# A change to a kernel

A Trainium2 kernel in raw Bass. Each change is traced through the code before it is run; then its result is given, and at the end why.

## The inputs

From the reference program:

~~~python
D_MODEL = 1024
BATCH = 1
SEQ = 512
DEPTH = 1
GRID_W = 64
D_MIX = D_MODEL
EPS = 1e-6
CONV_W = 256
CONV_K = 3
NA_HEADS = 4
NA_DH = 64
NA_W = NA_HEADS * NA_DH
NA_KH = 8
NA_KW = 16
GDN_HEADS = 4
GDN_DK = 128
GDN_DV = 128
GDN_W = GDN_HEADS * GDN_DV
GDN_CONV_K = 3
GDN_CHUNK = 64
GDN_QKV = 2 * GDN_HEADS * GDN_DK + GDN_W
IN_SPLITS = (CONV_W, CONV_W, CONV_W, NA_W, NA_W, NA_W, GDN_QKV, GDN_W, 2 * GDN_HEADS, 2 * GDN_HEADS)
D_IN = 3 * CONV_W + 3 * NA_W + GDN_QKV + GDN_W + 4 * GDN_HEADS
N_GROUPS = 4
EXPERTS_PER_GROUP = 8
N_EXPERTS = N_GROUPS * EXPERTS_PER_GROUP
TOP_K = 2
D_EXPERT = 512
MOE_BLOCK = 256
CHUNK = 64
GM_BLOCK = 128
GM_GROUP_DIM = 128
GM_WIDTH = D_MODEL
GM_GROUPS = GM_WIDTH // GM_GROUP_DIM
HG_DK = 128
HG_DV = 128
HG_HEADS = D_MODEL // 128
HG_KWIDTH = HG_HEADS * HG_DK
HG_WIDTH = HG_HEADS * HG_DV
HG_CHUNK = 16
D_FF = -((-8 * D_MODEL) // (3 * 256)) * 256
PLE_DIM = 256
ALPHA = (2.0 * DEPTH) ** 0.25
BETA = (8.0 * DEPTH) ** -0.25
def setup_inputs(seed=0):
    out = dict(first_inputs(seed))
    for name, value in second_inputs(seed + 1).items():
        if name != "x":
            out[name + "_2"] = value
    for name, value in third_inputs(seed + 2).items():
        if name != "x":
            out[name + "_3"] = value
    return out
def setup_inputs(seed=0):
    import zlib
    import numpy as np
    out = dict(_drawn_inputs(seed))
    spreads = {}
    factors = {'gdn_norm_w': 2.909,
     'router_group_b': 4.058,
     'router_expert_b': 3.47,
     'post_norm1_3': 8.0,
     'conv_b_3': 2.783,
     'conv_ln_g_3': 2.692,
     'conv_b_out_3': 2.743,
     'lambda_q1_3': 8.0,
     'lambda_k1_3': 6.316,
     'head_norm_3': 3.004,
     'pre_norm2_3': 2.756}
    for name, (base, spread) in spreads.items():
        noise = np.random.default_rng([zlib.crc32(name.encode()), seed]).standard_normal(out[name].shape)
        drawn = base * np.exp(spread * noise) if base else spread * noise
        out[name] = __import__('jax').numpy.asarray(drawn.astype(out[name].dtype))
    for name, factor in factors.items():
        out[name] = (out[name] * factor).astype(out[name].dtype)
    return out
~~~

## The kernel

This version passes the check below. Parts that the changes do not touch are left out, as marked.

~~~python
from contextlib import ExitStack
import concourse.bass as bass
from concourse import mybir
ALU = mybir.AluOpType
ACT = mybir.ActivationFunctionType
AX_X = mybir.AxisListType.X
F32 = mybir.dt.float32
R = mybir.dt.float32r
I32 = mybir.dt.int32
U32 = mybir.dt.uint32
P = 128
T = 512
TT = T // P
D = 1024
KD = D // P
# ... lines 16 to 18 left out
NA_H, NA_DH, GRID, NA_ROWS = 4, 64, 64, 8
# ... lines 20 to 180 left out
        g.also = None
        held[slot], slot = g, (slot + 1) % places
        g.first_tile = tile
        tile += g.tiles
        used += g.tiles == 0 and not g.apart
        g.release = ("tile_ready", tile) if g.tiles else ("partial_ready", used)
# ... lines 187 to 191 left out
def build(nc, w, out):
    L, order = plan(w)
    ctx = ExitStack()
    with ctx:
        sems = {}
        def sem(name):
            if name not in sems:
                sems[name] = ctx.enter_context(nc.semaphore(name))
            return sems[name]
        def signal(name):
            return sem(CHAIN_OF[name][0])
        def seen(name, value):
            chain, base = CHAIN_OF[name]
            return sem(chain), base + value
# ... lines 206 to 234 left out
        small = sb("small", [P, 384])
        bank = [ctx.enter_context(nc.psum_tensor(f"bank{i}", [P, 512], F32)) for i in range(8)]
# ... lines 237 to 239 left out
        def sq(name):
            return square[:, SQ[name], :]
# ... lines 242 to 248 left out
        eps = small[:, 0:1]
# ... lines 250 to 266 left out
                pe.wait_ge(sem("tile_read"), tile - 3)
# ... lines 268 to 280 left out
                    mm.then_inc(sem("tile_ready"), 1)
# ... lines 282 to 287 left out
                mm.then_inc(sem("tile_ready"), 1)
# ... lines 289 to 301 left out
                        mm.then_inc(sem("tile_ready"), 1)
# ... lines 303 to 327 left out
                    slices[-1].free = ("tile_ready", g.first_tile + m + 1)
# ... lines 329 to 341 left out
        def split_high(act, s, high, rhs=None, rhs_high=None):
# ... lines 343 to 349 left out
        def split_low(eng, s, high, rhs=None, rhs_high=None, rhs_low=None):
# ... lines 351 to 359 left out
        def project_begin(pe, slices, high, r_high, r_low, ready, first):
            for i, s in enumerate(slices):
                tile, w_high = s.g.first_tile + s.m, s.shaped(high(s.q % 2))
                pe.wait_ge(sem("split_low"), s.q + 1)
                bank_free(pe, tile)
                for k in range(s.g.kt):
                    if i == 0:
                        pe.wait_ge(*ready(k))
                    out = bank[tile % 4][:]
                    pe.matmul(out, parts(w_high[:, k, :]), parts(r_high(k)), start=(k == 0), stop=False)
                    pe.matmul(out, parts(s.raw()[:, k, :]), parts(r_high(k)), start=False, stop=False)
            for i, s in enumerate(slices):
                tile, w_high = s.g.first_tile + s.m, s.shaped(high(s.q % 2))
                for k in range(s.g.kt):
                    if i == 0:
                        first(k)
                    mm = pe.matmul(bank[tile % 4][:], parts(w_high[:, k, :]), parts(r_low(k)), start=False,
                                   stop=(k == s.g.kt - 1))
                mm.then_inc(sem("tile_ready"), 1)
        def project_split(pe, slices, high, r_high, r_low, first=None, between=None, behind=None, among=None):
# ... lines 380 to 395 left out
                mm.then_inc(sem("tile_ready"), 1)
# ... lines 397 to 412 left out
                        mm.then_inc(sem("tile_ready"), 1)
                if not ends:
                    mm.then_inc(sem(s.free[0]), 1)
        def project_deep_split(pe, slices, high, r_high, r_low, start=True):
            for s in slices:
                g = s.g
                ends = g.tiles > 0 and s.k0 + 2 == g.kt
                pe.wait_ge(sem("split_low"), s.q + 1)
                for m in range(4):
                    if start:
                        bank_free(pe, g.first_tile + m)
                    c = slice(m * P, (m + 1) * P)
                    for k in range(2):
                        t = slice(k * T, (k + 1) * T)
                        mm = three_passes(pe, bank[(g.first_tile + m) % 4][:], s.shaped(high(s.q % 2))[:, k, c],
                                          s.raw()[:, k, c], r_high(s.q % 2)[:, t], r_low(s.q % 2)[:, t],
                                          start and k == 0, ends and k == 1)
                    if ends:
                        mm.then_inc(sem("tile_ready"), 1)
                if not ends:
                    mm.then_inc(sem(s.free[0]), 1)
                start = ends
# ... lines 435 to 438 left out
        def read_tile(eng, tile, first=False):
            eng.wait_ge(sem("tile_ready"), tile + 1)
            if first and tile:
                eng.wait_ge(sem("tile_read"), tile)
            return bank[tile % 4]
        def tiles_of(*gs):
            return [g.first_tile + m for g in gs for m in range(g.tiles)]
        def norm_at(n, what, v):
            shifted = [m for m in NORMS if m in SHIFTED]
            centered = [m for m in NORMS if m in CENTERED]
            rows_ = [m for m in NORMS if m != "n3"]
            among, per = {"squared": (NORMS, KD), "summed": (NORMS, KD), "std": (NORMS, 1), "rstd": (NORMS, 1),
                          "scaled": (rows_, KD), "out": (shifted, KD), "mean": (centered, 1),
                          "centered": (centered, KD)}[what]
            return sem(f"norm_{what}"), among.index(n) * per + v
        def keep_busy(pe, n, b):
            for _ in range(n):
                pe.matmul(bank[b][:], sq("ones"), square[:, 0:4, :].rearrange("p a n -> p (a n)"), start=True, stop=True)
# ... lines 457 to 460 left out
        def norm_sum(pe, n, k, squares):
            pe.wait_ge(*norm_at(n, "squared", k + 1))
            pe.matmul(bank[4][:], sq("mean"), squares(k % 2), start=(k == 0),
                      stop=(k == KD - 1)).then_inc(sem("norm_summed"), 1)
# ... lines 465 to 469 left out
        def norm_pe(pe, n, src, squares, ready=(), mean=True):
# ... lines 471 to 474 left out
        def norm_square(eng, n, k, src, squares):
            if k >= 2:
                eng.wait_ge(*norm_at(n, "summed", k - 1))
            if eng.engine == mybir.EngineType.Activation:
                ins = eng.activation(squares(k % 2), src, ACT.Square)
            else:
                ins = eng.tensor_tensor(squares(k % 2), src, src, ALU.mult)
            ins.then_inc(sem("norm_squared"), 1)
# ... lines 483 to 487 left out
        def norm_act(act, n, src, squares, rstd, e, shift=None, dst=None, ready=(), func=ACT.Identity,
                     high=None, between=None, each=None, squared=False, var=None, also=None, begin=None):
            for s, v in ready:
                act.wait_ge(s, v)
            act.preload_act_table_set("natural_log_exp_and_others")
            for k in range(KD) if not squared else ():
                if n in CENTERED:
                    act.wait_ge(*norm_at(n, "centered", k + 1))
                if each:
                    act.wait_ge(*each(k))
                norm_square(act, n, k, src(k), squares)
            if between:
                between()
            if var is not None:
                act.wait_ge(sem("norm_var"), 1)
            norm_root(act, n, rstd, e, var)
            if begin:
                begin()
            if n in SHIFTED:
                for k in range(KD):
                    act.wait_ge(*norm_at(n, "scaled", k + 1))
                    out = parts(high(k)) if high else dst(k)
                    act.activation(out, dst(k), func, bias=shift(k)).then_inc(sem("norm_out"), 1)
                    if also and k:
                        also(k - 1)
                if also:
                    also(KD - 1)
        def norm_dve(dve, n, src, rstd, gain, dst, xc=None, ready=(), between=None,
                     centre=None, last=None, also=None):
            for s, v in ready:
                dve.wait_ge(s, v)
            if n in CENTERED:
                dve.wait_ge(*norm_at(n, "mean", 1))
                for k in range(KD):
                    if centre:
                        ins = centre(k)
                    else:
                        ins = dve.tensor_tensor(xc(k), src(k), bank[5][:], ALU.subtract)
                    ins.then_inc(sem("norm_centered"), 1)
            if between:
                between()
            dve.wait_ge(*norm_at(n, "rstd", 1))
            if last:
                last()
            for k in range(KD):
                dve.scalar_tensor_tensor(dst(k), xc(k) if n in CENTERED else src(k), gain(k), rstd, ALU.mult,
                                         ALU.mult).then_inc(sem("norm_scaled"), 1)
                if also and k:
                    also(k - 1)
            if also:
                also(KD - 1)
        X = lambda k: x[:, k, :]
        Hn = lambda k: h[:, k, :]
        W = lambda i: A[:, i, :]
        nv = A[:, 10:12, :].rearrange("p a (b n) -> p (a b) n", b=2)
        bias = A[:, 36:44, :].rearrange("p a n -> p (a n)").rearrange("p (h n) -> p h n", h=NA_H)
# ... lines 544 to 547 left out
            act.dma_start(square[:, :, :], w["squares"]).then_inc(sem("squares_in"), 16)
# ... lines 549 to 575 left out
            mm.then_inc(sem("tile_ready"), 1)
# ... lines 577 to 580 left out
            dve.tensor_tensor(heads(t), heads(b[:]), spread(sq("ident"), 4), ALU.mult).then_inc(sem("tile_read"), 1)
            dve.wait_ge(sem("tile_read"), g.first_tile + 1)
# ... lines 583 to 599 left out
            dve.tensor_copy(mod_raw[:, j:j + 4], b[:, 0:4]).then_inc(sem("tile_read"), 1)
            dve.wait_ge(sem("tile_read"), g.first_tile + 1)
# ... lines 602 to 607 left out
            mm.then_inc(sem("tile_ready"), 1)
# ... lines 609 to 624 left out
            act.activation(mod_raw[:, j:j + 4], b[:, 0:4], ACT.Copy).then_inc(sem("tile_read"), 1)
# ... lines 626 to 630 left out
                dve.wait_ge(sem("tile_read"), g.first_tile + 1)
# ... lines 632 to 655 left out
            s.free = ("tile_ready", kv.first_tile + m + 1)
        for s in value_slices:
            s.free = ("tile_ready", kv.first_tile + kv.tiles)
# ... lines 659 to 686 left out
            mm.then_inc(sem("tile_ready"), 1)
            in_project(pe, kv_slices[:1])
            sum_apart_pe(pe, L["ada6"][0])
            pe.wait_ge(sem("tile_read"), g.first_tile + 1)
# ... lines 691 to 704 left out
                mm.then_inc(sem("tile_ready"), 1)
# ... lines 706 to 736 left out
                act.activation(W(12 + j), b[:], ACT.Copy).then_inc(sem("tile_read"), 1)
# ... lines 738 to 743 left out
            act.activation(ab_rows, b[0:16, :], ACT.Copy).then_inc(sem("tile_read"), 1)
            b = read_tile(act, kv.first_tile)
            act.activation(W(8), b[:], ACT.Copy).then_inc(sem("tile_read"), 1)
# ... lines 747 to 751 left out
            act.activation(W(9), b[:], ACT.Copy).then_inc(sem("tile_read"), 1)
# ... lines 753 to 755 left out
                act.activation(nv[:, t, :], b[:, 0:256], ACT.Copy).then_inc(sem("tile_read"), 1)
# ... lines 757 to 765 left out
                act.activation(W(dst), b[:], ACT.Copy).then_inc(sem("tile_read"), 1)
# ... lines 767 to 771 left out
                act.activation(W(24 + j), b[:], ACT.Silu).then_inc(sem("tile_read"), 1)
# ... lines 773 to 797 left out
                dve.wait_ge(sem("tile_read"), tile + 1)
# ... lines 799 to 816 left out
                dve.wait_ge(sem("tile_read"), L["cc_in"][0].first_tile + 4)
# ... lines 818 to 859 left out
            pe.wait_ge(sem("tile_read"), L["xq_in"][0].first_tile + 4)
            scores(0)
            pe.wait_ge(sem("tile_read"), L["z_in"][0].first_tile + 4)
# ... lines 863 to 979 left out
        def gdn_softplus_act(act):
            sp = tmp[:, 32:64]
# ... lines 982 to 1190 left out
        def scan_pe(pe):
            pe.wait_ge(*seen("scan_zero", 2))
            def each(g, i):
# ... lines 1194 to 1295 left out
        def scan_act(act):
            for i in range(GN):
                if i == 1:
                    act.wait_ge(*seen("scan_zero", 2))
                for g in range(2):
# ... lines 1301 to 1303 left out
                    for jj in range(2):
                        j = 2 * g + jj
                        ins = act.activation(v_new[:, j * P:(j + 1) * P], bank[g][:, (2 + jj) * P:(3 + jj) * P], ACT.Copy,
                                             scale=beta_step[:, i, j:j + 1])
# ... lines 1308 to 1361 left out
                act.wait_ge(sem("tile_read"), L["out"][0].first_tile + j + 1)
# ... lines 1363 to 1369 left out
                    .then_inc(sem("tile_read"), 1)
# ... lines 1371 to 1471 left out
        def route_dve(dve):
# ... lines 1473 to 1554 left out
            each = wide[:, 0:768].rearrange("p (s a n) -> p s a n", s=8, a=3)
# ... lines 1556 to 1620 left out
            sp.wait_ge(sem("tile_ready"), L["out"][-1].first_tile + 4)
# ... lines 1622 to 1735 left out
                dve.tensor_scalar(gain_mean(k), sq("mean"), col("final_norm_w", k), None, ALU.mult)
# ... lines 1737 to 1830 left out
        TMP = lambda i: W(44 + i)
# ... lines 1832 to 1840 left out
        def load_weights(sp, gs):
            for g in gs:
                if g.held:
                    name, v = g.held.release
                    sp.wait_ge(sem(name), v)
                if g.also:
                    name, v = g.also
                    sp.wait_ge(sem(name) if isinstance(name, str) else name, v)
                sp.dma_start(ring_tile(g), g.src).then_inc(sem(f"ring_loaded{g.slot}"), 16)
        def block1_pe(pe):
# ... lines 1851 to 1881 left out
        def block1_act(act):
            setup_act(act)
            norm_act(act, "n1", X, n1_sq, n1_r, eps, shift=lambda k: mod[:, k:k + 1], dst=Hn,
                     high=in_x_high, begin=lambda: in_begin_act(act), ready=((sem("x_in"), 16), seen("small_set", 1)))
# ... lines 1886 to 1907 left out
        def block1_dve(dve):
# ... lines 1909 to 1925 left out
            norm_dve(dve, "n1", X, n1_r, lambda k: mod[:, 8 + k:9 + k], Hn, between=modulation,
                     also=lambda k: in_low(dve, k))
# ... lines 1928 to 1969 left out
        def block2_loads(act):
            act.wait_ge(*norm_at("n3", "squared", 1))
# ... lines 1972 to 2026 left out
        def gmlp_dve(dve):
# ... lines 2028 to 2035 left out
                    dve.tensor_tensor(v_tok(t)[:, c], b[:], row2(3)[:, c], ALU.add).then_inc(sem("tile_read"), 1)
# ... lines 2037 to 2062 left out
            dve.wait_ge(sem("tile_read"), L["u2"][-1].first_tile + 4)
# ... lines 2064 to 2077 left out
                dve.wait_ge(sem("tile_read"), tile + 1)
# ... lines 2079 to 2082 left out
            dve.wait_ge(sem("tile_ready"), L["ga2"][-1].first_tile + 4)
            for k in range(KD):
                dve.tensor_copy(parts(Hn(k)), parts(x0_low(k))).then_inc(signal("x0_moved"), 1)
            split_low(dve, fqi_slices[1], fqi_high)
        def gmlp_act(act):
# ... lines 2088 to 2091 left out
                    act.wait_ge(sem("tile_read"), g.first_tile + t + 1)
                    v = v_tok(t)[:, 512 * j:512 * j + 512]
                    act.activation(v, v, ACT.Gelu_apprx_tanh).then_inc(signal("v_gelu"), 1)
            for j, tile in enumerate(tiles_of(*L["u2"])):
                split_high(act, gm_slices[10 + j], gm_high)
                b = read_tile(act, tile, j == 0)
                act.activation(W(8 + j), b[:], ACT.Gelu_apprx_tanh, bias=col("b_in_2", j)).then_inc(sem("tile_read"), 1)
                if j == 2:
                    act.wait_ge(*seen("v_moments", TT))
                    act.activation(v_rstd, moments[:, :, 1], ACT.Sqrt, bias=ln_eps).then_inc(signal("v_std"), 1)
# ... lines 2102 to 2104 left out
            for j, tile in enumerate(tiles_of(*L["wa2"])):
                split_high(act, gm_slices[18 + j], gm_high)
                b = read_tile(act, tile)
                act.activation(W(j), b[:], ACT.Copy).then_inc(sem("tile_read"), 1)
# ... lines 2109 to 2115 left out
                    .then_inc(sem("tile_read"), 1)
# ... lines 2117 to 2142 left out
        def lb_act(act):
            act.wait_ge(*seen("lb_diff", 2))
            act.activation(lb, small[:, 152:160], ACT.Sigmoid).then_inc(signal("lb"), 1)
            act.activation(one_less_lb, small[:, 152:160], ACT.Sigmoid, scale=-1.0).then_inc(signal("lb"), 1)
            act.wait_ge(*seen("lb", 2))
        def hg_in_act(act):
            def log_f(j):
                act.wait_ge(*seen("hg_f", j + 1))
                act.activation(W(16 + j), W(16 + j), ACT.Ln).then_inc(signal("hg_logf"), 1)
            for j, tile in enumerate(tiles_of(*L["f2"])):
# ... lines 2153 to 2155 left out
                act.activation(W(16 + j), b[:], ACT.Sigmoid, bias=col("b_in_2", 24 + j)).then_inc(sem("tile_read"), 1)
# ... lines 2157 to 2159 left out
            for j, tile in enumerate(tiles_of(*L["q2"])):
                split_high(act, fqi_slices[10 + j], fqi_high)
                b = read_tile(act, tile)
                act.activation(W(24 + j), b[:], ACT.Silu, bias=col("b_in_2", 16 + j)).then_inc(sem("tile_read"), 1)
            for s in fqi_slices[18:]:
                split_high(act, s, fqi_high)
        def hg_in_dve(dve):
# ... lines 2167 to 2169 left out
                dve.wait_ge(sem("tile_read"), tile + 1)
# ... lines 2171 to 2182 left out
                    dve.tensor_tensor(i_tok(t)[:, c], b[:], bias_i[:, c], ALU.add).then_inc(sem("tile_read"), 1)
                for s in group[3:]:
                    split_low(dve, s, fqi_high)
            dve.wait_ge(sem("tile_ready"), L["i2"][-1].first_tile + 4)
            for k in range(KD):
                dve.tensor_tensor(X(k), parts(X(k)), parts(Hn(k)), ALU.add).then_inc(signal("x0_whole"), 1)
            dve.wait_ge(*seen("hg_k", KD))
            dve.wait_ge(sem("tile_read"), L["i2"][-1].first_tile + 4)
# ... lines 2191 to 2199 left out
                    mm.then_inc(sem("tile_ready"), 1)
                between(i)
        def wo_mean(pe, k):
            pe.wait_ge(sem("tile_read"), L["wo2"][0].first_tile + k + 1)
            norm_mean(pe, k, X)
        def hg_pe(pe):
            project_split(pe, fq_slices, fqi_high, X, Hn, first=lambda k: pe.wait_ge(*seen("x0_moved", k + 1)))
# ... lines 2207 to 2266 left out
        def hg_dve(dve):
# ... lines 2268 to 2276 left out
            def differences(j):
                dve.wait_ge(*seen("hg_b", 2 * j + 2))
                for i, span in enumerate(SPANS):
                    half = span // 2
# ... lines 2281 to 2289 left out
            def products(j):
# ... lines 2291 to 2294 left out
                for i, span in enumerate(SPANS):
                    half = span // 2
# ... lines 2297 to 2347 left out
                dve.tensor_tensor(W(16 + j), W(16 + j), b[:], ALU.mult).then_inc(sem("tile_read"), 1)
                dve.wait_ge(sem("tile_read"), tile + 1)
# ... lines 2350 to 2357 left out
                dve.scalar_tensor_tensor(X(j), X(j), ALPHA, b[:], ALU.mult, ALU.add).then_inc(sem("tile_read"), 1)
        def hg_act(act):
            def exps_within(j):
                act.wait_ge(*seen("hg_b", 2 * j + 1))
                act.activation(hg_q0(j), hg_b16(j), ACT.Exp).then_inc(signal("hg_exp"), 1)
                act.activation(hg_k0(j), hg_b16(j), ACT.Exp, scale=-1.0).then_inc(signal("hg_exp"), 1)
                act.wait_ge(*seen("hg_b", 2 * j + 2))
                act.activation(hg_start(j), hg_b128(j), ACT.Exp).then_inc(signal("hg_exp"), 1)
                act.activation(decays[:, 4 * j:4 * j + 4], hg_b128(j).rearrange("p (a n) -> p a n", n=P)[:, :, P - 1],
                               ACT.Exp).then_inc(signal("hg_exp"), 1)
            def exps_between(j):
                act.wait_ge(*seen("hg_d", 2 * j + 1))
                act.activation(hg_levels(j), hg_levels(j), ACT.Exp).then_inc(signal("hg_exp"), 1)
                act.wait_ge(*seen("hg_d", 2 * j + 2))
                act.activation(hg_end(j), hg_end(j), ACT.Exp).then_inc(signal("hg_exp"), 1)
            def out_copy(j):
                act.wait_ge(*seen("hg_o", j + 1))
                act.activation(W(24 + j), bank[5][:], ACT.Copy).then_inc(signal("hg_out"), 1)
            exps_within(0)
            exps_between(0)
            for j, tile in enumerate(tiles_of(*L["g2"])):
# ... lines 2379 to 2387 left out
                act.activation(W(16 + j), bank[6][:], ACT.Copy).then_inc(signal("hg_ktok"), 1)
                b = read_tile(act, tile, j == 0)
                act.activation(h[:, j, :], b[:], ACT.Identity, bias=col("b_in_2", 40 + j)).then_inc(sem("tile_read"), 1)
            out_copy(HH - 1)
            def log(j):
                act.wait_ge(*seen("hg_summed", j + 1))
                act.activation(hg_r(j), bank[4 + j % 2][:], ACT.Ln, bias=eps, scale=1.0 / P).then_inc(sem("hg_logged"), 1)
            act.wait_ge(*seen("hg_out", HH))
            act.preload_act_table_set("natural_log_exp_and_others")
            for j in range(HH):
                if j >= 2:
                    act.wait_ge(*seen("hg_summed", j - 1))
                act.activation(hg_square(j), W(24 + j), ACT.Square).then_inc(signal("hg_squared"), 1)
# ... lines 2401 to 2404 left out
            for j in range(HH):
                act.activation(hg_r(j), hg_r(j), ACT.Exp, scale=-0.5).then_inc(signal("hg_std"), 1)
            act.wait_ge(sem("tile_read"), L["g2"][-1].first_tile + 4)
            for j in range(HH):
                act.activation(h[:, j, :], h[:, j, :], ACT.Silu).then_inc(sem("hg_gates"), 1)
            for j, tile in enumerate(tiles_of(*L["gb2"])):
                b = read_tile(act, tile)
                act.activation(W(16 + j), b[:], ACT.Sigmoid, bias=col("b_in_2", 56 + j)).then_inc(sem("tile_read"), 1)
# ... lines 2413 to 2472 left out
        def ffn2_act(act):
            for j, tile in enumerate(tiles_of(*L["pg2"])):
                split_high(act, ffn_slices[j + 2], ffn_high)
                b = read_tile(act, tile, j == 0)
                act.activation(W(22 + j), b[:], ACT.Sigmoid, bias=col("b_ple_gate_2", j)).then_inc(sem("tile_read"), 1)
                act.wait_ge(*seen("x1_split", j + 1))
                act.activation(X(j), X(j), ACT.Identity, bias=col("ln1_b_2", j)).then_inc(sem("x1_shifted"), 1)
                if j == 3:
                    for k in range(2):
                        act.wait_ge(*seen("p_turned", k + 1))
                        act.activation(p_t(k), bank[6 + k][:], ACT.Copy).then_inc(signal("p_ready"), 1)
# ... lines 2484 to 2489 left out
                    act.activation(W(at), b[:], ACT.Silu).then_inc(sem("tile_read"), 1)
# ... lines 2491 to 2498 left out
            for j, s in enumerate(down_slices):
                if j == 1:
                    act.wait_ge(sem("tile_ready"), up_tiles[-1] + 1)
                if j == DEEP2 - 1:
                    act.wait_ge(sem("tile_read"), up_tiles[-1] + 1)
# ... lines 2504 to 2506 left out
                if j == 3:
                    act.wait_ge(*seen("lam_sums", 1))
                    act.activation(lam_sum, lam_sum, ACT.Exp).then_inc(signal("lam_exp"), 1)
# ... lines 2510 to 2513 left out
            dve.scalar_tensor_tensor(X(j), X(j), ALPHA, b[:], ALU.mult, ALU.add).then_inc(sem("tile_read"), 1)
        def down_add(dve, j):
            dve.wait_ge(sem("tile_read"), L["down2"][2 if j < 4 else 5].first_tile + j % 4 + 1)
# ... lines 2517 to 2523 left out
                dve.tensor_tensor(W(22 + j), W(22 + j), b[:], ALU.mult).then_inc(sem("tile_read"), 1)
# ... lines 2525 to 2563 left out
        def block2_pe(pe):
# ... lines 2565 to 2570 left out
        def block2_act(act):
            block2_loads(act)
            n3_ln0_act(act)
            norm_act(act, "ln0", X, TMP, W(46), ln_eps, shift=lambda k: col("ln0_b_2", k), dst=X, var=W(46), high=x0_high,
                     squared=True)
# ... lines 2576 to 2589 left out
        def block2_dve(dve):
            lb_dve(dve)
            step = ordered(dve, "ln0_dve")
            for i in range(4):
                dve.wait_ge(*norm_at("n3", "squared", 2 * i + 2))
# ... lines 2595 to 2597 left out
            def variance():
                dve.wait_ge(*norm_at("n3", "rstd", 1))
# ... lines 2600 to 2602 left out
                dve.wait_ge(*norm_at("ln0", "summed", KD))
                dve.tensor_tensor(W(46), bank[4][:], square3, ALU.mult).then_inc(sem("norm_var"), 1)
            def x0_split(k):
                dve.wait_ge(*norm_at("ln0", "out", k + 1))
# ... lines 2607 to 2614 left out
            def x1_low(k):
                dve.wait_ge(*norm_at("ln1", "out", k + 1))
# ... lines 2617 to 2624 left out
        def block2_sync(sp):
            sp.wait_ge(sem("moe_written"), 1)
# ... lines 2627 to 2629 left out
        gain1, gain2 = small[:, 96:104], small[:, 104:112]
# ... lines 2631 to 2706 left out
        def in3_act(act):
# ... lines 2708 to 2719 left out
            for n, tile in enumerate(rope_tiles):
# ... lines 2721 to 2724 left out
                act.activation(W(14 + n % 2), b[:], ACT.Copy).then_inc(sem("tile_read"), 1)
            for j, g in enumerate(L["v3"]):
                for i in range(3):
                    split_next(32 + 4 * j + i)
                for t in range(TT):
                    b = read_tile(act, g.first_tile + t)
                    act.activation(v3_tok(t)[:, 512 * j:512 * j + 512], b[:], ACT.Copy).then_inc(sem("tile_read"), 1)
# ... lines 2732 to 2750 left out
        def in3_dve(dve):
# ... lines 2752 to 2798 left out
            norm_dve(dve, "conv_ln", lambda k: W(16 + k), conv_r, lambda k: col("conv_ln_g_3", k),
# ... lines 2800 to 2811 left out
        def diff_pe(pe):
            pe.wait_ge(*norm_at("conv_ln", "std", 1))
            pe.wait_ge(*norm_at("conv_ln", "centered", KD))
# ... lines 2815 to 2824 left out
            def turn(u):
# ... lines 2826 to 2829 left out
                for k in range(q + 1):
                    mm = pe.transpose(head(bank[0][:], k), head(probs(u, 0), k), sq("ident"))
# ... lines 2832 to 2857 left out
            def back(q):
# ... lines 2859 to 2861 left out
                for i in range(2):
                    for k in range(4):
                        mm = pe.transpose(head(bank[2 + i][:], k),
                                          att_rows(q)[:, (4 * i + k) * P:(4 * i + k + 1) * P], sq("ident"))
# ... lines 2866 to 2889 left out
        def diff_act(act):
            def exps(u):
# ... lines 2892 to 2896 left out
                for j in range(2):
                    act.activation(probs(u, j)[:, 0:n], bank[4 + 2 * (u % 2) + j][:, 0:n], ACT.Exp,
                                   bias=d_max(u)[:, j:j + 1], scale=SCALE3, accum_out=d_sum(u)[:, j:j + 1])\
                        .then_inc(signal("diff_exp"), 1)
            def copy_t(u):
# ... lines 2902 to 2905 left out
                act.activation(probs_t(u)[:, 0:n], bank[0][:, 0:n], ACT.Copy).then_inc(signal("diff_probs_t"), 1)
            def rows_of(u):
# ... lines 2908 to 2913 left out
                act.activation(att_rows(q)[:, i * P:(i + 1) * P], o, ACT.Copy, scale=r)
                act.activation(bank[2 + u % 2][:, P:2 * P], o, ACT.Square, scale=r, accum_out=d_square(q)[:, i:i + 1])\
                    .then_inc(signal("diff_squared"), 1)
                if i == DIFF_H - 1:
                    act.wait_ge(*seen("diff_squared", u + 1))
                    act.activation(d_square(q), d_square(q), ACT.Ln, bias=eps, scale=1.0 / P)\
                        .then_inc(sem("diff_logged"), 1)
                    act.wait_ge(sem("diff_logged"), q + 1)
                    act.activation(d_square(q), d_square(q), ACT.Exp, scale=-0.5).then_inc(signal("diff_std"), 1)
            act.preload_act_table_set("natural_log_exp_and_others")
            for u in range(len(dunits)):
# ... lines 2925 to 2929 left out
                for k in range(2 * u, min(2 * u + 2, KD)):
                    act.wait_ge(*norm_at("conv_ln", "out", k + 1))
# ... lines 2932 to 2943 left out
        def diff_dve(dve):
# ... lines 2945 to 2957 left out
            def maxes(u):
# ... lines 2959 to 2965 left out
                for j in range(2):
                    ins = dve.tensor_reduce(d_max(u)[:, j:j + 1], bank[4 + 2 * (u % 2) + j][:, 0:n], AX_X, ALU.max,
# ... lines 2968 to 3012 left out
            co_read(KD - 1)
            merge(3)
            norm_rows(TT - 1)
            for i in range(2):
                to_gates(TT - 1, range(4 * i, 4 * i + 4))
                merge(4 + i)
            for n in range(3, 6):
                merged_low(n)
            split_low(dve, coo_slices[9], coo_high)
        ff1_slices = tile_slices(*L["ff1"])
        ff2_slices = deep_slices(*L["ff2"])
        DEEP3 = len(ff2_slices) // 2
        for i in range(2):
            ff2_slices[i].before = ff1_slices[len(ff1_slices) - 2 + i]
        assert ff1_slices[-2].q % 2 == ff2_slices[0].q % 2
        ff2_first = ff2_slices[0].q % 2
        deep_rhs_high = lambda slot: two(44) if slot == ff2_first else in_h(0)
        deep_rhs_low = lambda slot: two(46) if slot == ff2_first else in_h(2)
        ff2_square = lambda j: Hn(4 + j)
        ff1_high = lambda slot: two(40 + 2 * slot)
        ff2_rhs = lambda j: two(2 * (j % DEEP3))
        def out3_pe(pe):
            project_split(pe, wo3_slices, coo_high, lambda k: W(8 + k), W,
                          first=lambda k: pe.wait_ge(sem("merged3_split"), 5 + k // 4),
# ... lines 3037 to 3057 stand in the diff
                act.activation(ff2_square(j), W(32 + j), ACT.Square).then_inc(sem("norm_squared"), 1)
        def out3_act(act):
            for n in range(3, 6):
                merged_high(act, n)
            split_high(act, coo_slices[9], coo_high)
            for j, tile in enumerate(tiles_of(*L["wo3"])):
                if j + 10 < len(coo_slices):
                    split_high(act, coo_slices[j + 10], coo_high)
                b = read_tile(act, tile, j == 0)
                norm_square(act, "post1", j, b[:], TMP)
                act.activation(W(16 + j), b[:], ACT.Copy).then_inc(sem("tile_read"), 1)
            norm_act(act, "post1", lambda k: W(16 + k), TMP, W(46), eps, squared=True)
# ... lines 3070 to 3076 stand in the diff
                split_high(act, ff2_slices[j], ff1_high, ff2_rhs(j), deep_rhs_high)
            for j, tile in enumerate(tiles_of(*L["ff1"])):
                if j + 2 < len(ff1_slices):
                    split_high(act, ff1_slices[j + 2], ff1_high)
                else:
# ... lines 3082 to 3095 stand in the diff
                split_low(dve, s, coo_high)
            dve.wait_ge(sem("tile_read"), L["wo3"][-1].first_tile + 4)
            def x_att(k):
                dve.wait_ge(*norm_at("post1", "scaled", k + 1))
                dve.tensor_tensor(X(k), X(k), W(16 + k), ALU.add).then_inc(signal("x_att"), 1)
            def ff1_first():
                for s in ff1_slices[:2]:
                    split_low(dve, s, ff1_high)
            def h3_low(k):
                dve.wait_ge(*norm_at("pre2", "out", k + 1))
                dve.scalar_tensor_tensor(parts(Hn(k)), Hn(k), mod[:, 24 + k:25 + k], parts(W(32 + k)), ALU.add,
                                         ALU.subtract).then_inc(signal("h3_split"), 1)
            norm_dve(dve, "post1", lambda k: W(16 + k), W(46), lambda k: gain1[:, k:k + 1], lambda k: W(16 + k), also=x_att)
# ... lines 3109 to 3114 stand in the diff
                else:
                    n = j - D_FF3 // P + 2
# ... lines 3117 to 3127 stand in the diff
            diff_pe(pe)
            out3_pe(pe)
        def block3_act(act):
            norm_act(act, "pre1", X, TMP, W(46), eps, shift=lambda k: mod[:, k:k + 1], dst=Hn, squared=True,
                     high=in3_x_high)
            in3_act(act)
            diff_act(act)
            out3_act(act)
        def block3_dve(dve):
            for k in range(KD):
                dve.wait_ge(*norm_at("ln2", "out", k + 1))
                norm_square(dve, "pre1", k, X(k), TMP)
            def in3_first():
                for s in in3_slices[:2]:
                    split_low(dve, s, in3_high)
            def h3_low(k):
                dve.wait_ge(*norm_at("pre1", "out", k + 1))
                dve.scalar_tensor_tensor(parts(Hn(k)), Hn(k), mod[:, k:k + 1], parts(in3_x_high(k)), ALU.add,
                                         ALU.subtract).then_inc(signal("h3_in_split"), 1)
            norm_dve(dve, "pre1", X, W(46), lambda k: mod[:, 8 + k:9 + k], Hn, between=in3_first, also=h3_low)
# ... lines 3148 to 3177 stand in the diff
        @block.sync
        def _(sp):
            for f in sync_program:
                f(sp)
        @block.tensor
        def _(pe):
            for f in tensor_program:
                f(pe)
        @block.scalar
        def _(act):
            for f in scalar_program:
                f(act)
        @block.vector
        def _(dve):
            for f in vector_program:
                f(dve)
        @block.gpsimd
        def _(pool):
            for f in pool_program:
                f(pool)
def squares():
    import numpy as np
    s, c = np.arange(P)[:, None], np.arange(P)[None, :]
    chunk = s // GC == c // GC
    s64, c64 = s % GC, np.arange(GC)[None, :]
# ... lines 3203 to 3209 left out
    m = {
        "ident": s == c, "ones": s >= 0 * c, "mean": (s >= 0 * c) / D,
# ... lines 3212 to 3247 left out
def lay_out(inputs):
# ... lines 3249 to 3260 left out
    arrays["squares"] = squares()
# ... lines 3262 to 3275 left out
~~~

## The check

Each version is built for the chip and then run in the instruction-level simulator with its race detector on. The run must end, and the outputs must be finite and agree with the reference within bounds. A version can fail by a data race, a semaphore race, a deadlock, NaN or inf, wrong values, a read of memory that it has not written, or a refusal by the build. The simulator fills memory that was never written with NaN and refuses most reads of bytes that still belong to an earlier tile.

## Change 1, to the kernel above

~~~diff
--- before.py
+++ after.py
@@ -3037,21 +3037,56 @@
                           behind=lambda k: norm_sum(pe, "post1", k, TMP))
             norm_sum(pe, "post1", KD - 1, TMP)
             norm_pe(pe, "pre2", None, TMP)
-            project_begin(pe, ff1_slices[:2], ff1_high, lambda k: W(32 + k), Hn, lambda k: norm_at("pre2", "out", k + 1),
+            project_begin(pe, ff1_slices[:2], ff1_high, lambda k: W(32 + k), Hn, lambda k: x_turn_pe(pe, k) or norm_at("pre2", "out", k + 1),
                           lambda k: pe.wait_ge(*seen("h3_split", k + 1)))
             project_split(pe, ff1_slices[2:], ff1_high, lambda k: W(32 + k), Hn)
             project_deep_split(pe, ff2_slices[:DEEP3 + 6], ff1_high, deep_rhs_high, deep_rhs_low)
             for k in range(4):
-                norm_sum(pe, "post2", k, lambda i, k=k: ff2_square(k))
-            project_deep_split(pe, ff2_slices[DEEP3 + 6:], ff1_high, deep_rhs_high, deep_rhs_low, False)
+                pe.wait_ge(*norm_at("post2", "squared", k + 1))
+                f_sum_pe(pe, k, ff2_square(k))
+            pe.wait_ge(sem("f_gained"), 4)
+            for t in range(TT):
+                if t == 3:
+                    project_deep_split(pe, ff2_slices[DEEP3 + 6:DEEP3 + 8], ff1_high, deep_rhs_high, deep_rhs_low, False)
+                    pe.wait_ge(sem("f_kept"), 1)
+                for k in range(4):
+                    mm = pe.transpose(bank[5 + t % 3][:, k * P:(k + 1) * P], W(32 + k)[:, t * P:(t + 1) * P], sq("ident"))
+                mm.then_inc(sem("f_turned"), 1)
+            project_deep_split(pe, ff2_slices[DEEP3 + 8:], ff1_high, deep_rhs_high, deep_rhs_low, False)
+            pe.wait_ge(sem("f_kept"), TT)
             for k in range(4, KD):
-                norm_sum(pe, "post2", k, TMP)
+                pe.wait_ge(sem("f_squared"), k - 3)
+                f_sum_pe(pe, k, f_square(k)).then_inc(sem("f_summed"), 1)
+                pe.wait_ge(sem("f_gained"), k + 1)
+                for t in range(TT):
+                    mm = pe.transpose(f_bank(t)[:, (k - 4) * P:(k - 3) * P], W(32 + k)[:, t * P:(t + 1) * P], sq("ident"))
+            mm.then_inc(sem("f_turned"), 1)
+        f_square = lambda k: W(4 + k)
+        f_bank = lambda t: bank[5 + t] if t < 3 else bank[tiles_of(*L["ff2"])[4] % 4]
+        f_mean, f_rstd = small[:, 188:192], small[:, 192:196]
+        def f_sum_pe(pe, k, squares):
+            for t in range(TT):
+                mm = pe.matmul(bank[4][:, KD * t + k:KD * t + k + 1], squares[:, t * P:(t + 1) * P], sq("mean")[:, 0:1],
+                               start=True, stop=True)
+            return mm
+        def x_turn_pe(pe, g):
+            pe.wait_ge(*seen("x_att", 4 * (g // TT) + 4))
+            if g >= 3:
+                pe.wait_ge(sem("x_turn_kept"), g - 2)
+            for k in range(4):
+                mm = pe.transpose(bank[5 + g % 3][:, k * P:(k + 1) * P],
+                                  X(4 * (g // TT) + k)[:, (g % TT) * P:(g % TT + 1) * P], sq("ident"))
+            mm.then_inc(sem("x_turned"), 1)
+        def x_turn_act(act, g):
+            act.wait_ge(sem("x_turned"), g + 1)
+            act.activation(W(28 + g) if g < TT else X(g - TT), bank[5 + g % 3][:], ACT.Copy).then_inc(sem("x_turn_kept"), 1)
         def ff2_out(act, half):
             for j, tile in enumerate(tiles_of(*L["ff2"])[4 * half:4 * half + 4]):
                 b = read_tile(act, tile, half == j == 0)
                 if half:
-                    norm_square(act, "post2", 4 + j, b[:], TMP)
-                act.activation(W(32 + 4 * half + j), b[:], ACT.Copy).then_inc(sem("tile_read"), 1)
+                    act.activation(f_square(4 + j), b[:], ACT.Square).then_inc(sem("f_squared"), 1)
+                else:
+                    act.activation(W(32 + j), b[:], ACT.Copy).then_inc(sem("tile_read"), 1)
         def ff2_squares(act):
             for j, tile in enumerate(tiles_of(*L["ff2"])[:4]):
                 act.wait_ge(sem("tile_read"), tile + 1)
@@ -3070,7 +3105,8 @@
             for s in ff1_slices[:2]:
                 split_high(act, s, ff1_high)
             norm_act(act, "pre2", X, TMP, W(46), eps, shift=lambda k: mod[:, 24 + k:25 + k], dst=Hn,
-                     each=lambda k: seen("x_att", k + 1), high=lambda k: W(32 + k))
+                     each=lambda k: seen("x_att", k + 1), high=lambda k: W(32 + k),
+                     also=lambda g: x_turn_act(act, g))
             def ff2_high(j):
                 if j < DEEP3:
                     act.wait_ge(*seen("ff1_squared", 2 * j + 2))
@@ -3082,14 +3118,23 @@
                     ff2_high(j - D_FF3 // P + 2)
                 act.wait_ge(sem("tile_read"), tile + 1)
                 act.activation(W(j), W(j), ACT.Square).then_inc(signal("ff1_squared"), 1)
+                if 8 <= j < 8 + TT:
+                    act.activation(X(j - 4), W(20 + j), ACT.Copy).then_inc(sem("x_moved"), 1)
             for j in range(2, len(ff2_slices)):
                 ff2_high(j)
                 if j == DEEP3:
                     ff2_out(act, 0)
                 if j == DEEP3 + 1:
                     ff2_squares(act)
+                for t in (0, 1) if j == DEEP3 + 7 else (2,) if j == DEEP3 + 8 else (3,) if j == DEEP3 + 9 else ():
+                    act.wait_ge(sem("f_turned"), t + 1)
+                    act.activation(W(t), bank[5 + t % 3][:], ACT.Copy).then_inc(sem("f_kept"), 1)
+            act.preload_act_table_set("natural_log_exp_and_others")
             ff2_out(act, 1)
-            norm_act(act, "post2", lambda k: W(32 + k), TMP, W(46), eps, squared=True)
+            act.wait_ge(sem("f_mean"), 1)
+            act.activation(f_rstd, f_mean, ACT.Ln, bias=eps).then_inc(sem("f_logged"), 1)
+            act.wait_ge(sem("f_logged"), 1)
+            act.activation(f_rstd, f_rstd, ACT.Exp, scale=-0.5).then_inc(sem("f_rstd"), 1)
         def out3_dve(dve):
             step = ordered(dve, "out3_dve")
             for s in coo_slices[10:]:
@@ -3109,6 +3154,8 @@
             norm_dve(dve, "pre2", X, W(46), lambda k: mod[:, 32 + k:33 + k], Hn, between=ff1_first, also=h3_low)
             for j, tile in enumerate(tiles_of(*L["ff1"])):
                 b = read_tile(dve, tile, j == 0)
+                if j >= 28:
+                    dve.wait_ge(sem("x_moved"), j - 27)
                 dve.tensor_scalar(W(j), b[:], 0.0, None, ALU.max).then_inc(sem("tile_read"), 1)
                 if j + 2 < len(ff1_slices):
                     split_low(dve, ff1_slices[j + 2], ff1_high)
@@ -3117,11 +3164,25 @@
                     split_low(dve, ff2_slices[n], ff1_high, ff2_rhs(n), deep_rhs_high, deep_rhs_low)
             for j in range(2, len(ff2_slices)):
                 split_low(dve, ff2_slices[j], ff1_high, ff2_rhs(j), deep_rhs_high, deep_rhs_low)
-            dve.wait_ge(sem("tile_read"), L["ff2"][-1].first_tile + 4)
-            def x_done(k):
-                dve.wait_ge(*norm_at("post2", "scaled", k + 1))
-                dve.tensor_tensor(X(k), X(k), W(32 + k), ALU.add).then_inc(signal("x_done"), 1)
-            norm_dve(dve, "post2", lambda k: W(32 + k), W(46), lambda k: gain2[:, k:k + 1], lambda k: W(32 + k), also=x_done)
+                if j == DEEP3 + 3:
+                    for k in range(4):
+                        dve.wait_ge(*norm_at("post2", "squared", k + 1))
+                        dve.tensor_scalar(W(32 + k), W(32 + k), gain2[:, k:k + 1], None, ALU.mult)\
+                            .then_inc(sem("f_gained"), 1)
+            for k, tile in enumerate(tiles_of(*L["ff2"])[4:], 4):
+                b = read_tile(dve, tile)
+                dve.tensor_scalar(W(32 + k), b[:], gain2[:, k:k + 1], None, ALU.mult).then_inc(sem("f_gained"), 1)
+            dve.wait_ge(sem("f_summed"), 4)
+            dve.tensor_reduce(f_mean, bank[4][:, 0:TT * KD].rearrange("p (t k) -> p t k", k=KD), AX_X, ALU.add)\
+                .then_inc(sem("f_mean"), 1)
+            dve.wait_ge(sem("f_rstd"), 1)
+            for i in range(2 * TT):
+                t = i % TT
+                if i == TT:
+                    dve.wait_ge(sem("f_turned"), TT + 1)
+                dve.scalar_tensor_tensor(x_turned(i), W(t) if i < TT else f_bank(t)[:], f_rstd[:, t:t + 1], x_turned(i),
+                                         ALU.mult, ALU.add).then_inc(signal("x_done"), 1)
+        x_turned = lambda i: X(4 + i) if i < TT else X(i - TT)
         def block3_pe(pe):
             norm_pe(pe, "pre1", X, TMP)
             in3_pe(pe)
@@ -3148,30 +3209,15 @@
             in3_dve(dve)
             diff_dve(dve)
             out3_dve(dve)
-        def final_pe(pe):
-            keep_busy(pe, 7, 0)
-            for i in range(2 * TT):
-                if i % TT == 0:
-                    pe.wait_ge(*seen("x_done", 4 * (i // TT) + 4))
-                if i >= 4:
-                    pe.wait_ge(sem("final_copied"), i - 3)
-                for k in range(4):
-                    mm = pe.transpose(bank[4 + i % 4][:, k * P:(k + 1) * P],
-                                      X(4 * (i // TT) + k)[:, (i % TT) * P:(i % TT + 1) * P], sq("ident"))
-                mm.then_inc(sem("final_turned"), 1)
-        def final_act(act):
-            for i in range(2 * TT):
-                act.wait_ge(sem("final_turned"), i + 1)
-                act.activation(W(i), bank[4 + i % 4][:], ACT.Copy).then_inc(sem("final_copied"), 1)
         def final_sync(sp):
             for i in range(2 * TT):
-                sp.wait_ge(sem("final_copied"), i + 1)
-                sp.dma_start(out.rearrange("b (t p) (c n) -> t p c (b n)", p=P, c=2)[i % TT][:, i // TT, :], W(i))\
+                sp.wait_ge(*seen("x_done", i + 1))
+                sp.dma_start(out.rearrange("b (t p) (c n) -> t p c (b n)", p=P, c=2)[i % TT][:, i // TT, :], x_turned(i))\
                     .then_inc(sem("stored"), 16)
             sp.wait_ge(sem("stored"), 16 * 2 * TT)
         sync_program = (block1_sync, block2_sync, final_sync)
-        tensor_program = (block1_pe, block2_pe, block3_pe, final_pe)
-        scalar_program = (block1_act, block2_act, block3_act, final_act)
+        tensor_program = (block1_pe, block2_pe, block3_pe)
+        scalar_program = (block1_act, block2_act, block3_act)
         vector_program = (block1_dve, block2_dve, block3_dve)
         pool_program = (block1_pool,)
         block = ctx.enter_context(nc.Block())
~~~

### Trace

1. The hunks, in order.
- `project_begin` for ff1: `ready` becomes `x_turn_pe(pe, k) or norm_at(...)`. It touches banks 5-7, `x_turned` and `x_turn_kept`.
- End of `out3_pe`: `f_sum_pe` writes columns of bank 4; transposes go to banks 5-7 and later to the bank of ff2 tile 4. Semaphores are `f_gained`, `f_turned`, `f_kept`, `f_squared`, `f_summed`.
- Helpers: `f_square` is W(8..11) for k=4..7, and `f_mean`/`f_rstd` are `small[:, 188:196]`.
- `ff2_out`: half 1 only squares, without `tile_read`.
- Scalar: `also=x_turn_act`, four moves W(28..31) to X(4..7), copies to W(0..3), then Ln and Exp.
- Vector: an `x_moved` wait, gains, a reduce, and eight final adds.
- `final_pe` and `final_act` go; `final_sync` stores from `x_turned(i)`.

2. Handshake of `x_turn_pe`. It returns None, so `or` yields the norm wait. PE does turn 0, waits for out 1, does its matmuls, then turn 1. Scalar does out 0, out 1, then `also(0)`, which waits `x_turned` 1. PE posted that before it needed out 1. Middle trip: `also(3)` follows out 4 and needs turn 3; turn 3 needs kept 1 and PE past out 3, both earlier. Last: `also(7)` needs turn 7, which needs kept 5. No cycle. The `split_low` waits at the head of `project_begin` are fed by `ff1_first`, before the scaling loop.

3. Overwriting X(0..3). `x_turn_act(4)` writes X(0) after out 5, whose wait `norm_at(n, "scaled", k + 1)` proves six Vector reads finished. Its own `x_turned` wait of 5 proves turns 0..3, the only PE readers of X(0..3), are done. g=7 writes X(3) under stronger counts. This closes.

4. W(28..31) are written by g=0..3 and read back by Scalar at j=8..11. Is that a same-engine read after write without a wait? Scalar waited `x_turned` 8 in `also(7)`, and PE had waited kept 5 before posting turn 7. So writes 0..4 are complete through PE. The destinations X(4..7) were last read by turns 4..7, covered by the same wait. Vector overwrites W(28) at j=28 only after `x_moved` 1, and W(31) after 4. Earlier users of W(28..31) lie partly in omitted lines.

5. Early half. PE runs deep slices 0..21, with DEEP3=16 from 32 ff1 tiles. Scalar reads half 0 at j=16 and squares at j=17; `tile_read` orders its own copies. PE waits four squares, then `f_gained` 4, which Vector posts after `split_low` 19. PE has already used slice 21, so Vector passes there without needing this PE step. The in-place gain on W(32..35) follows the squared waits, and the sums read Hn(4..7), so nothing is lost.

6. The t loop: t=0,1,2 go to banks 5,6,7 and post `f_turned` 1..3. Their previous readers were `x_turn_act(6)`, `(7)`, `(5)`; `f_gained` follows later Scalar work, and the Trainium skill says ScalarE's queue is strict FIFO. At t=3 PE does slices 22 and 23, waits `f_kept` 1, and reuses bank 5. Scalar at j=23 needs turns 1 and 2, posted before slice 22; at j=24 it needs slot release from slice 22; at j=25 it needs turn 4, after kept 1. No cycle. W(0..3) were rhs for slices 0,1,16,17, consumed before slice 21.

7. `f_sum_pe`: lhsT is [128,128], the moving operand is one column of `mean`, the output is [128,1] at column 8t+k. All 32 columns 0..31 are written. Each `start=True` clears bits over the bank but leaves data, as the Trainium skill states for PSUM. The reduce over [P,4,8] gives [P,4], and `f_summed` 4 follows the earlier sums in matmul order. The value is the mean of squares, since `mean` holds 1/D.

8. Late half. Scalar squares tile 4+j from its bank into W(8..11); Vector reads the same bank with `read_tile(dve, tile)`. Each waits only on `tile_ready`, so two engines may read one bank at once. The Trainium skill says the hardware raises a collision even for read against read. Is this a fault here? The data do not conflict, and whether the check counts reads against reads is not shown. It stays open as the main risk.

9. Reuse of tile 4's bank. PE transposes t=3 into it at k=4, after `f_squared` 1 and `f_gained` 5, so both readers are done. Banks 5-7 are covered by `f_kept` 4. The last `f_turned` makes 5, and Vector waits TT+1=5. W(8..11), W(36..39) and the bank columns (k-4)·128 agree.

10. Root and final add. `f_logged` separates Ln from Exp. `f_rstd` reaches Vector after all Scalar copies, including X(0..3) and W(0..3). The Vector operand mix is one PSUM tensor at most. For i<4, W(t) carries features 0..511 and X(4+t) the same half; for i≥4, `f_bank(t)` pairs with X(t). x + f·gain·rstd matches the removed norm. SP waits x_done i+1, and the total stays 8.

11. Removed increments. Half 1 of ff2 no longer posts `tile_read`; its visible waiter was the removed Vector wait, and no later `bank_free` exists. `norm_squared` stops at 4 for post2; in the printed code no later norm follows, though the NORMS list is omitted. The net growth is nine semaphores; the current count and users of small columns 188..195 are in omitted lines.

12. Weighing: no cycle, no lost wait and no wrong index appears. The riskiest new access is the shared Scalar/Vector read in step 8; it is read only, and the following PE write is closed by `pe.wait_ge(sem("f_gained"), k + 1)` and the `f_squared` wait. A pass is forecast, with a bank conflict as the leading alternative.

Verdict before the run: it passes the check (chance of passing: 71 in 100).

### Result

The version failed with a data race.

~~~text
PsumBankConflict: PSUM bank conflict (core 0): Activation READ(bank0) and the earlier DVE READ(bank0) both use PSUM bank 0, partitions 0-31, and nothing orders them: the earlier instruction is DVE instruction #2640 and engine Activation is only synchronized with DVE instructions through #2639.
Prior Instruction I-20707 : DVE TensorScalarPtr wait:S[tile_ready]>=325 out=[dt.float32@A_set+18432:[[24576, 128], [1, 512]]] in=[dt.float32@bank0_set:[[512, 128], [1, 512]], dt.float32@small_set+108:[[384, 128], [1, 1]]] op0=AluOpType.mult reverse0=False op1=AluOpType.bypass reverse1=False apply_transpose=False is_tensor_scalar_addr=False is_scalar_tensor_tensor=False is_tensor_tensor_scan=False negate_second_output=False  update:S[f_gained]++1
Current Instruction I-16091 : ACT Activation wait:S[tile_ready]>=325 out=[dt.float32@A_set+4096:[[24576, 128], [1, 512]]] in=[dt.float32@bank0_set:[[512, 128], [1, 512]], 0, 1, 0] func=ActivationFunctionType.Square  update:S[f_squared]++1
~~~

## Trying a fix

Step 8 found it: both READ(bank0) lines wait only for `tile_ready` 325, the DVE one posting `f_gained` and the Activation `Square` posting `f_squared`. A repair must order the pair for all four late tiles; `f_squared` already counts Scalar's reads, so Vector can wait for it.

~~~diff
--- before.py
+++ after.py
@@ -3171,4 +3171,5 @@
                             .then_inc(sem("f_gained"), 1)
             for k, tile in enumerate(tiles_of(*L["ff2"])[4:], 4):
+                dve.wait_ge(sem("f_squared"), k - 3)
                 b = read_tile(dve, tile)
                 dve.tensor_scalar(W(32 + k), b[:], gain2[:, k:k + 1], None, ALU.mult).then_inc(sem("f_gained"), 1)
~~~

Vector reads late tile k only after Scalar's square number k - 3, so banks 0 to 3 are read by one engine at a time. No cycle arises: Scalar's four squares wait only for `tile_ready`, and PE already needs both counts before it reuses tile 4's bank. The remaining risk is a fault that the stopped run hid, such as another user of `small[:, 188:196]` in left-out lines, or the final adds. Chance of passing: 85 in 100.

The patched version passed the check.

The run confirms that ordering the late pairs through `f_squared` clears the reported conflict and that no other fault stops the check; the patched version was not run on a chip. The patch cures the fault and keeps every part of the change. It gives up only Vector's freedom to read a late tile before, or together with, Scalar's square of that tile.

## Why change 1 failed

The deciding rule, in the message and in the Trainium skill's PSUM page, is that two engines may not touch one bank and quadrant unordered, reads included. That page reports error status 1004 and mostly wrong data for colliding readers, so reads that overlap in time could give wrong data on a chip.

Before the change Scalar did both reads of each late tile, `norm_square` then Copy, and Vector waited on `tile_read` before it touched the copies.

The trace in hindsight. Step 8 failed at its close. It found the exact pair, then left it open because "whether the check counts reads against reads is not shown". Yet the step had itself cited the Trainium skill's rule that read against read collides. That the data do not conflict is no defence, because the conflict is over the bank.

Step 12 then treated the access as "read only", with the following PE write closed by `f_gained` and `f_squared`. Those waits order each read before PE's transposes into the bank. They order nothing between Scalar and Vector. In the printed code `f_squared` was waited on only by PE, and Scalar had no wait on `f_gained`. Step 8 therefore sufficed to forecast a failure.

To carry over. When a change gives a PSUM tile a second reader on another engine, look for a semaphore ordering the two reads with each other; a shared `tile_ready` wait and a later wait by the writer do not.
